# A change to a kernel

A Trainium2 kernel in Tile. Each change is traced through the code before it is run; then its result is given, and at the end why.

## The inputs

From the reference program:

~~~python
D_MODEL = 1024
BATCH = 1
SEQ = 512
DEPTH = 1
DEC_BATCH = 8
DEC_SEQ = 4
PAST_LEN = 2048
PAGE_SIZE = 128
D_ATT = D_MODEL // 2
D_SSM = D_MODEL - D_ATT
HEAD_DIM = 64
N_HEADS = D_ATT // HEAD_DIM
SSM_GROUP = 16
N_SSM_GROUPS = D_SSM // SSM_GROUP
SSM_STATE = 64
BRANCHES = ((128, 1), (512, 4), (2048, 16))
W_MAX = max(w for w, _ in BRANCHES)
N_BUCKETS = 32
MAX_DISTANCE = W_MAX
D_FF = ((8 * D_MODEL // 3 + 127) // 128) * 128
D_PLE = 256
D_IN = 3 * D_ATT + D_SSM
BLOCK_Q = 128
EPS = 1e-6
NEG = -1e30
kernel_name = 'hybrid_dilated_attn_s5_decoder_step'
_drawn_inputs = setup_inputs
def setup_inputs(seed: int = 0) -> dict:
    key = jax.random.key(seed)
    ks = iter(jax.random.split(key, 40))
    f32 = jnp.float32
    def nrm(shape, scale):
        return scale * jax.random.normal(next(ks), shape, f32)
    def gain(shape):
        return 1.0 + 0.05 * jax.random.normal(next(ks), shape, f32)
    cache_len = min(W_MAX, PAST_LEN)
    G, N, I = N_SSM_GROUPS, SSM_STATE, SSM_GROUP
    return {
        'x_prompt': nrm((BATCH, SEQ, D_MODEL), 1.0),
        'x_sample': nrm((DEC_BATCH, DEC_SEQ, D_MODEL), 1.0),
        'p_prompt': nrm((DEPTH, BATCH, SEQ, D_PLE), 1.0),
        'p_sample': nrm((DEPTH, DEC_BATCH, DEC_SEQ, D_PLE), 1.0),
        'cache_k': nrm((DEPTH, DEC_BATCH, cache_len, N_HEADS, HEAD_DIM), 1.0),
        'cache_v': nrm((DEPTH, DEC_BATCH, cache_len, N_HEADS, HEAD_DIM), 1.0),
        'state_ssm_re': nrm((DEPTH, DEC_BATCH, G, N), 0.1),
        'state_ssm_im': nrm((DEPTH, DEC_BATCH, G, N), 0.1),
        'rel_bias': nrm((N_BUCKETS, N_HEADS), 0.5),
        'w_in': nrm((DEPTH, D_MODEL, D_IN), D_MODEL ** -0.5),
        'w_out': nrm((DEPTH, D_MODEL, D_MODEL), D_MODEL ** -0.5),
        'norm_mix': gain((DEPTH, D_MODEL)),
        'norm_att_out': gain((DEPTH, D_ATT)),
        'norm_ssm_out': gain((DEPTH, D_SSM)),
        'norm_ffn': gain((DEPTH, 2, D_MODEL)),
        'ffn_w_gate': nrm((DEPTH, 2, D_MODEL, D_FF), D_MODEL ** -0.5),
        'ffn_w_up': nrm((DEPTH, 2, D_MODEL, D_FF), D_MODEL ** -0.5),
        'ffn_w_down': nrm((DEPTH, 2, D_FF, D_MODEL), D_FF ** -0.5),
        'ssm_a_re': -0.5 * jnp.exp(nrm((DEPTH, G, N), 0.02)),
        'ssm_a_im': jnp.pi * jnp.arange(N, dtype=f32)[None, None, :] + nrm((DEPTH, G, N), 0.02),
        'ssm_log_dt': jax.random.uniform(next(ks), (DEPTH, G), f32, math.log(1e-3), math.log(1e-1)),
        'ssm_b_re': nrm((DEPTH, G, N, I), (2 * I) ** -0.5),
        'ssm_b_im': nrm((DEPTH, G, N, I), (2 * I) ** -0.5),
        'ssm_c_re': nrm((DEPTH, G, I, N), (2 * N) ** -0.5),
        'ssm_c_im': nrm((DEPTH, G, I, N), (2 * N) ** -0.5),
        'ssm_d': nrm((DEPTH, D_SSM), 1.0),
        'w_glu': nrm((DEPTH, D_SSM, D_SSM), D_SSM ** -0.5),
        'b_glu': nrm((DEPTH, D_SSM), 0.01),
        'norm_ple': gain((DEPTH, D_MODEL)),
        'w_ple_gate': nrm((DEPTH, D_MODEL, D_MODEL), D_MODEL ** -0.5),
        'w_ple_proj': nrm((DEPTH, D_PLE, D_MODEL), D_PLE ** -0.5),
        'norm_final': gain((D_MODEL,)),
    }
def setup_inputs(seed=0):
    import zlib
    import numpy as np
    out = dict(_drawn_inputs(seed))
    spreads = {}
    factors = {'ssm_a_re': 17.137, 'b_glu': 24.797, 'norm_ple': 8.0}
    for name, (base, spread) in spreads.items():
        noise = np.random.default_rng([zlib.crc32(name.encode()), seed]).standard_normal(out[name].shape)
        drawn = base * np.exp(spread * noise) if base else spread * noise
        out[name] = __import__('jax').numpy.asarray(drawn.astype(out[name].dtype))
    for name, factor in factors.items():
        out[name] = (out[name] * factor).astype(out[name].dtype)
    return out
~~~

## The kernel

This version passes the check below. Parts that the changes do not touch are left out, as marked.

~~~python
import math
from contextlib import ExitStack
import numpy as np
import concourse.bass as bass
import concourse.tile as tile
from concourse import mybir
from concourse.masks import make_identity
from concourse._compat import with_exitstack
F32 = mybir.dt.float32
F32R = mybir.dt.float32r
I32 = mybir.dt.int32
AF = mybir.ActivationFunctionType
ALU = mybir.AluOpType
AX = mybir.AxisListType
P = 128
D = 1024
KB = D // P
S = 512
DB, DS = 8, 4
NS = DB * DS
NT = S + NS
HT = NT // 2
FF = 2816
FB = FF // P
DA = 512
HB = DA // P
NH, HD = 8, 64
G, N, I = 32, 64, 16
T = 8
NC = S // T
CC = NC + 2 * DB
CY = NC + DB
PAST = 2048
EPS = 1e-6
NEG = -1e30
BRANCHES = ((128, 1), (512, 4), (2048, 16))
NBUCK = 32
NFAR = 96
# ... lines 39 to 46 stand in the diff
    large = np.minimum(exact + (ratio * (NBUCK - exact)).astype(np.int64), NBUCK - 1)
    return np.where(dist < exact, dist, large)
def _shape_constants():
    oh = np.zeros((NBUCK + 1, OHC), np.float32)
    def put(cols, dist, branches):
        dist = np.asarray(dist, np.int64)
        cnt = np.zeros(dist.shape, np.int64)
        for b in branches:
            w, d = BRANCHES[b]
            cnt += (dist >= 0) & (dist <= w) & (dist % d == 0)
# ... lines 57 to 67 left out
    for t in range(DS):
        put(OHB + t * P + p, P + t - p, (0,))
        bt = np.arange(NS)
# ... lines 71 to 80 left out
def decoder_step(ctx: ExitStack, tc: tile.TileContext, a: dict, o: list):
    nc = tc.nc
    V, A, PE, SP, Q = nc.vector, nc.scalar, nc.tensor, nc.sync, nc.gpsimd
    def dram(t, off, dims):
        return bass.AP(tensor=t.tensor, offset=t.offset + off, ap=dims)
    base = ctx.enter_context(tc.tile_pool(name="base", bufs=1))
    wpool = ctx.enter_context(tc.tile_pool(name="wpool", bufs=1))
    small = ctx.enter_context(tc.tile_pool(name="small", bufs=2))
    dpool = ctx.enter_context(tc.tile_pool(name="dpool", bufs=1, space=bass.MemoryType.DRAM))
    def sb(pool, shape, name, dt=F32, **kw):
        return pool.tile(shape, dt, name=name, **kw)
    qD = dpool.tile([NS, DA], F32, name="qD")
    btD = dpool.tile([NH, P, 641], F32, name="btD")
    rvD = dpool.tile([NH, 640], F32, name="rvD")
    pD = dpool.tile([8, P, 512], F32, name="pD")
    coD = dpool.tile([8, P, 576], F32, name="coD")
    mD = dpool.tile([P, G, P], F32, name="mD")
    tabD = dpool.tile([4, P, 512], F32, name="tabD")
    ident = sb(base, [P, P], "ident")
# ... lines 100 to 106 left out
    gains = sb(base, [P, 6, KB], "gains")
    x = sb(base, [P, KB, NT], "x")
    xh = [sb(base, [P, HB, NT], f"xh{i}", F32R) for i in range(2)]
    xl = [sb(base, [P, HB, NT], f"xl{i}", F32R) for i in range(2)]
# ... lines 111 to 113 left out
    bglu = sb(base, [P, HB], "bglu")
    dsk = sb(base, [P, HB], "dsk")
    bfar = sb(base, [P, NH], "bfar")
    bnear = sb(base, [P, NH], "bnear")
    bb1 = sb(base, [P, DS, NH], "bb1")
    bnew = sb(base, [NS, DB, DS, NH], "bnew")
    h0 = sb(base, [P, 2, DB, 16], "h0")
    hA = sb(base, [P, 2, DB, 16], "hA")
    r8 = sb(base, [P, 16], "r8")
    hfin = sb(base, [P, 2, 16], "hfin")
    hs = sb(base, [P, 2, DB, 16], "hs")
    wlist, wsplit = [], []
    def wplan(src, nk):
        wlist.append((src, nk))
# ... lines 128 to 134 stand in the diff
            lo = wpool.tile([P, 8, P], F32R, name="wlo", bufs=WB)
            V.tensor_tensor(lo[:, :nk, :], raw[:, :nk, :], hi[:, :nk, :].bitcast(F32), ALU.subtract)
            wsplit.append((hi, lo))
    wused = [0]
    def wtile():
        while len(wsplit) < WB - 1:
            n = len(wsplit)
            wemit()
            if len(wsplit) == n:
                break
        w = wsplit.pop(0)
        wused[0] += 1
        return w
    def wsrc(w, ncol, k0, nk, c0):
        return dram(w, k0 * P * ncol + c0, [[ncol, P], [P * ncol, nk], [1, P]])
    def mm3(ps, w, k, zh, zl, first, last):
        hi, lo = w
        for n, (wt, z) in enumerate(((hi, zh), (hi, zl), (lo, zh))):
            for h in range(2):
                PE.matmul(ps[:, h, :HT], wt[:, k, :], z[:, h * HT:(h + 1) * HT],
                          start=first and n == 0, stop=last and n == 2)
    def xk(k):
        return xh[k // HB][:, k % HB, :], xl[k // HB][:, k % HB, :]
    def v2(ap):
        return ap.rearrange("p (h n) -> p h n", h=2)
# ... lines 160 to 174 left out
    class Stat:
        def __init__(self, n):
            self.n = n
            self.acc = sb(small, [P, NT], "sacc", bufs=2)
            self.k = 0
        def add(self, src):
            if self.k == 0:
                A.activation(self.acc, src, AF.Square)
            else:
                sq = tmp()
                A.activation(sq, src, AF.Square)
                V.tensor_add(self.acc, self.acc, sq)
            self.k += 1
        def finish(self):
            pt = psm()
            for i in range(4):
                PE.matmul(pt[:, i:i + 1], self.acc[:, i * P:(i + 1) * P], ones[:, 0:1], start=True, stop=True)
            PE.matmul(pt[:NS, 4:5], self.acc[:, S:], ones[:, 0:1], start=True, stop=True)
            ms = sb(small, [P, 4, 5], "ms")
            V.memset(ms[:, 0, 4:5], 1.0)
            V.tensor_scalar(ms[:, 0, 0:4], pt[:, 0:4], 1.0 / self.n, EPS, ALU.mult, ALU.add)
            V.tensor_scalar(ms[:NS, 0, 4:5], pt[:NS, 4:5], 1.0 / self.n, EPS, ALU.mult, ALU.add)
            rsqrt_small(ms[:, 0, :], ms[:, 1, :], ms[:, 2, :], ms[:, 3, :])
            pb = psm2()
            for i in range(5):
                w = P if i < 4 else NS
                dg = sb(small, [P, P], "diag", bufs=2)
                V.tensor_scalar(dg[:w, :w], ident[:w, :w], ms[:w, 3, i:i + 1], None, ALU.mult)
                PE.matmul(flat(pb)[:, i * P:i * P + w], ones[:w, :], dg[:w, :w], start=True, stop=True)
            rb = sb(small, [P, NT], "rstd", bufs=2)
            A.copy(rb, flat(pb)[:, :NT])
            return rb
# ... lines 207 to 215 left out
    def split_gain(src, g, hi, lo):
        A.activation(hi, src, AF.Copy, scale=g)
        V.scalar_tensor_tensor(lo, src, g, hi.bitcast(F32), ALU.mult, ALU.subtract)
    def split(src, hi, lo):
        A.copy(hi, src)
        V.tensor_tensor(lo, src, hi.bitcast(F32), ALU.subtract)
    cur = {}
    def tmp():
        return cur["s2"].tile([P, NT], F32, name="s2", tag="s2")
    def s2(shape, name, dt=F32):
        return cur["s2"].tile(shape, dt, name=name, tag="s2")
    def psm(shape=None, name="sm"):
        return cur["sm"].tile(shape or [P, 512], F32, name=name, tag="sm")
    def psm2():
        return cur["acc"].tile([P, 2, 512], F32, name="acc", tag="acc")
    acc = psm2
    def phase(st, n_acc, n_sm, n_s2):
        cur["acc"] = st.enter_context(tc.tile_pool(name="psA", bufs=n_acc, space=bass.MemoryType.PSUM))
        cur["sm"] = st.enter_context(tc.tile_pool(name="psS", bufs=n_sm, space=bass.MemoryType.PSUM))
        cur["s2"] = st.enter_context(tc.tile_pool(name="tmps", bufs=n_s2))
    FG = ((0, 11), (11, 11))
    def ffn_plan(idx):
        wg, wu, wd = (a[n][0, idx] for n in ("ffn_w_gate", "ffn_w_up", "ffn_w_down"))
        for f0, nf in FG:
            for f in range(nf):
                for w in (wg, wu):
                    wplan(wsrc(w, FF, 0, KB, (f0 + f) * P), KB)
            n1 = (nf + 1) // 2
            for m in range(KB):
# ... lines 245 to 265 stand in the diff
                split(u1, hh[:, f, :], hl[:, f, :])
                some_copy()
                work()
            n1 = (nf + 1) // 2
            for m in range(KB):
                ps = acc()
                for k0, nk in ((0, n1), (n1, nf - n1)):
                    w = wtile()
                    for k in range(nk):
                        kk = k0 + k
                        mm3(ps, w, k, hh[:, kk, :], hl[:, kk, :], kk == 0, kk == nf - 1)
                V.scalar_tensor_tensor(v2(x[:, m, :]), ps[:, :, :HT], 0.5, v2(x[:, m, :]), ALU.mult, ALU.add)
# ... lines 278 to 281 left out
    def next_norm(gidx, st):
        def f(m):
            st.add(x[:, m, :])
            zh, zl = xk(m)
            split_gain(x[:, m, :], gains[:, gidx, m:m + 1], zh, zl)
        return f
    class Lazy:
        def __init__(self, st):
            self.st, self.v = st, None
        def __call__(self):
            if self.v is None:
                self.v = self.st.finish()
            return self.v
    ffn_plan(0)
    for m in (0, 1, 2, 3, 12, 13, 14, 15, 4, 5, 6, 7, 8, 9, 10, 11):
        wplan(wsrc(a["w_in"][0], 2048, 0, KB, m * P), KB)
# ... lines 298 to 304 stand in the diff
        wplan(wsrc(a["w_ple_proj"][0], D, 0, 2, m * P), 2)
        wplan(wsrc(a["w_ple_gate"][0], D, 0, KB, m * P), KB)
    def setup(pool, s4):
        V.tensor_reduce(sel_h, ident.rearrange("p (x h) -> p h x", h=NH), AX.X, ALU.add)
        V.tensor_reduce(sel_t, ident.rearrange("p (t x) -> p t x", x=NH), AX.X, ALU.add)
        V.tensor_reduce(sel_i, ident.rearrange("p (g i) -> p i g", i=I), AX.X, ALU.add)
        oh = sb(pool, [NBUCK + 1, OHC], "oh")
        Q.dma_start(oh, a["const_oh"])
        bm = sb(pool, [NS, DB], "bm")
        Q.dma_start(bm, a["const_bm"])
        rel = sb(pool, [NBUCK + 1, NH], "rel")
        V.memset(rel, 1.0)
        Q.dma_start(rel[:NBUCK, :], a["rel_bias"])
        ps = psm()
# ... lines 319 to 332 left out
        for c0, n in ((0, 512), (512, 128)):
# ... lines 334 to 347 left out
        ps = psm()
# ... lines 349 to 392 left out
        sh, ch = col(), col()
        V.scalar_tensor_tensor(e1, zi, -1.0, zi, ALU.mult, ALU.max)
        A.activation(sh, zi, AF.Sin, scale=0.5)
        A.activation(ch, e1, AF.Sin, scale=-0.5, bias=halfpi)
        uc, us = col(), col()
# ... lines 398 to 410 left out
        def cmul(xr, xi, ar, ai, br, bi, t1, t2, neg_im=False):
# ... lines 412 to 459 left out
        for c4 in range(4):
# ... lines 461 to 487 left out
        for c4 in range(4):
# ... lines 489 to 515 left out
        for _ in range(3):
# ... lines 517 to 526 left out
        for hf in range(2):
            r_ = slice(8 * hf, 8 * hf + 8)
            tab = [s2([P, 8, NC], "tab") for _ in range(2)]
            t1, t2 = s2([P, 8, 32], "tt"), s2([P, 8, 32], "tt")
# ... lines 531 to 534 left out
            for k in (1, 2, 4, 8, 16, 32):
# ... lines 536 to 538 left out
                br, bi = (tab[i][:, :, k:k + 1].to_broadcast([P, 8, n]) for i in range(2))
# ... lines 540 to 550 left out
        t1, t2 = s2([P, DB, 16], "ht"), s2([P, DB, 16], "ht")
# ... lines 552 to 554 left out
    with ExitStack() as st:
# ... lines 556 to 564 left out
        ps = psm()
# ... lines 566 to 570 left out
        for i in range(5):
            w = P if i < 4 else NS
            for hf in range(2):
                xt = s2([P, 512], "xt")
                src = a["x_prompt"] if i < 4 else a["x_sample"]
# ... lines 576 to 579 left out
                dst = x[:, 4 * hf:4 * hf + 4, i * P:i * P + w]
                if n % 2:
                    V.tensor_copy(dst, ps[:, :, :w])
                else:
                    A.copy(dst, ps[:, :, :w])
                n += 1
        st0 = Stat(D)
        f = next_norm(0, st0)
        for m in range(KB):
            f(m)
        gen = setup(spool, None)
        def work():
            next(gen, None)
        st1 = Stat(D)
        r0 = Lazy(st0)
        ffn(0, hpool, r0, next_norm(1, st1), work)
        for _ in gen:
# ... lines 597 to 607 stand in the diff
        vt = sb(big, [P, 4, DA], "vt")
# ... lines 609 to 657 stand in the diff
                    for g in range(4):
# ... lines 659 to 679 stand in the diff
                cr, ci = tab[0][:, r_, :], tab[1][:, r_, :]
                V.tensor_tensor(t1, pss[0][:, :, :NC], cr, ALU.mult)
                V.tensor_tensor(t2, pss[1][:, :, :NC], ci, ALU.mult)
                V.tensor_tensor(gs[0][:, r_, :], t1, t2, ALU.add)
                V.tensor_tensor(t1, pss[1][:, :, :NC], cr, ALU.mult)
                V.tensor_tensor(t2, pss[0][:, :, :NC], ci, ALU.mult)
                V.tensor_tensor(gs[1][:, r_, :], t1, t2, ALU.subtract)
                for i in range(2):
# ... lines 688 to 701 stand in the diff
                V.tensor_copy(hfin[:, i, R_], H[i][:, :, NC])
                V.memset(H[i][:, :, 0], 0.0)
                V.tensor_copy(H[i][:, :, NC:CY], h0[:, i, :, R_].rearrange("p b r -> p r b"))
            yield
# ... lines 706 to 718 stand in the diff
                        PE.matmul(pss[gp][:, r, :], UC[:, 8 * bl + 2 * r + gp, 0:CY], mm[:, 2 * r + gp, :],
                                  start=True, stop=False)
# ... lines 721 to 733 stand in the diff
                        PE.transpose(ps[:, t, :], ys[:, 4 * th + t].rearrange("c g o -> c (g o)"), ident[:CY, :CY])
                    A.copy(z[:, :S].rearrange("p (c t) -> p t c", t=T)[:, 4 * th:4 * th + 4, :], ps[:, :, :NC])
# ... lines 736 to 844 stand in the diff
                for m in range(4):
# ... lines 846 to 868 stand in the diff
            V.tensor_tensor(mx[:NFAR], mx[:NFAR], fs(0, NFAR), ALU.max)
# ... lines 870 to 876 stand in the diff
            pm = psm()
# ... lines 878 to 904 stand in the diff
                PE.matmul(po[32 * b4:32 * b4 + 32, :], sc[:, 2, b4], vb[b4], start=True, stop=False)
            for b4 in range(4):
                PE.matmul(po[32 * b4:32 * b4 + 32, :], sc[:NS, 3, b4], vs, start=False, stop=False)
            for fi_, (src, np_, pz_) in enumerate(((far, NFAR, pz0), (near, P, pz1))):
# ... lines 909 to 947 stand in the diff
        for i in range(2):
            PE.transpose(ps[:, P * (i + 1):P * (i + 2)], hs[:, i].rearrange("p b r -> p (b r)"), ident)
        so = s2([P, 3 * P], "so")
        A.copy(so[:32, :P], ps[:32, :P])
        A.copy(so[:, P:], ps[:, P:3 * P])
        for i in range(2):
            SP.dma_start(dram(o[4 + i], 0, [[P, 16], [1, P]]), so[16 * i:16 * i + 16, :P])
            SP.dma_start(dram(o[8 + i], 0, [[P, P], [1, P]]), so[:, P * (i + 1):P * (i + 2)])
    with ExitStack() as st:
        phase(st, 3, 2, 8)
        st3 = Stat(D)
        with ExitStack() as st_h:
            hpool = st_h.enter_context(tc.tile_pool(name="hpool2", bufs=1))
# ... lines 961 to 967 left out
        for i in range(5):
            w = P if i < 4 else NS
            pt = s2([P, 256], "pt")
            src = a["p_prompt"] if i < 4 else a["p_sample"]
# ... lines 972 to 982 left out
        for m in range(KB):
# ... lines 984 to 987 left out
            pg = acc()
# ... lines 989 to 1008 left out
        ms = sb(small, [P, 4, 5], "ms")
# ... lines 1010 to 1028 left out
        with tc.manual_schedule(engines=ENG):
# ... lines 1030 to 1044 left out
~~~

## The check

Each version is built for the chip and then run in the instruction-level simulator with its race detector on. The run must end, and the outputs must be finite and agree with the reference within bounds. A version can fail by a data race, a semaphore race, a deadlock, NaN or inf, wrong values, a read of memory that it has not written, or a refusal by the build. The simulator fills memory that was never written with NaN and refuses most reads of bytes that still belong to an earlier tile. Tile gives a tile its slot at its first write; tiles of one tag take their slots in the order in which the code first writes them, while other ready work may be reordered; a deadlock over slots is found when the kernel is built.

## Change 1, to the kernel above

~~~diff
--- before.py
+++ after.py
@@ -39,8 +39,10 @@
 OHF, OHN, OHB, OHW, OHP = 0, 96, 224, 736, 864
 OHC = OHP + 640
 WB = 3
+RB = 3
 TS = True
 ENG = {mybir.EngineType.SP}
+MIX = {mybir.EngineType.PE, mybir.EngineType.Pool, mybir.EngineType.DVE, mybir.EngineType.Activation}
 def _bucket(dist):
     exact = NBUCK // 2
     ratio = np.log(np.maximum(dist, 1) / exact) / np.log(2048 / exact)
@@ -128,7 +130,7 @@
     def wemit():
         if len(wsplit) + wused[0] < len(wlist):
             src, nk = wlist[len(wsplit) + wused[0]]
-            raw = wpool.tile([P, 8, P], F32, name="raw", bufs=4)
+            raw = wpool.tile([P, 8, P], F32, name="raw", bufs=RB)
             SP.dma_start(raw[:, :nk, :], src)
             hi = wpool.tile([P, 8, P], F32R, name="whi", bufs=WB)
             A.copy(hi[:, :nk, :], raw[:, :nk, :])
@@ -245,21 +247,22 @@
                 for k0, nk in ((0, n1), (n1, nf - n1)):
                     wplan(wsrc(wd, D, f0 + k0, nk, m * P), nk)
     def ffn(idx, hpool, rstd, after_x, work):
+        KO = list(range(KB)) if idx == 0 else [4, 5, 6, 7, 0, 1, 2, 3]
         for gi, (f0, nf) in enumerate(FG):
             hh = sb(hpool, [P, nf, NT], "hh", F32R, bufs=1)
             hl = sb(hpool, [P, nf, NT], "hl", F32R, bufs=1)
             for f in range(nf):
                 pg = acc()
                 w = wtile()
-                for k in range(KB):
-                    mm3(pg, w, k, *xk(k), k == 0, k == KB - 1)
+                for k in KO:
+                    mm3(pg, w, k, *xk(k), k == KO[0], k == KO[-1])
                 g1 = tmp()
                 V.tensor_tensor(v2(g1), pg[:, :, :HT], v2(rstd()), ALU.mult)
                 A.activation(g1, g1, AF.Silu)
                 pu = acc()
                 w = wtile()
-                for k in range(KB):
-                    mm3(pu, w, k, *xk(k), k == 0, k == KB - 1)
+                for k in KO:
+                    mm3(pu, w, k, *xk(k), k == KO[0], k == KO[-1])
                 u1 = tmp()
                 V.tensor_tensor(v2(u1), pu[:, :, :HT], v2(rstd()), ALU.mult)
                 V.tensor_tensor(u1, u1, g1, ALU.mult)
@@ -298,7 +301,7 @@
     for m in range(4):
         wplan(wsrc(a["w_glu"][0], DA, 0, 4, m * P), 4)
     for half in (1, 0):
-        for m in range(KB):
+        for m in range(KB) if half else (4, 5, 6, 7, 0, 1, 2, 3):
             wplan(wsrc(a["w_out"][0], D, 4 * half, 4, m * P), 4)
     ffn_plan(1)
     for m in range(KB):
@@ -597,11 +600,15 @@
             pass
     st2 = Stat(D)
     with ExitStack() as st:
-        phase(st, 2, 4, 12)
+        st.enter_context(tc.manual_schedule(engines=MIX))
+        phase(st, 2, 4, 6)
         big = st.enter_context(tc.tile_pool(name="big", bufs=1))
         s4p = st.enter_context(tc.tile_pool(name="s4p", bufs=6))
         f5p = st.enter_context(tc.tile_pool(name="f5p", bufs=2))
+        sp5 = st.enter_context(tc.tile_pool(name="sp5", bufs=7))
         s4 = lambda shape, name: s4p.tile(shape, F32, name=name, tag="s4")
+        kq = s4
+        s5 = lambda shape, name: sp5.tile(shape, F32, name=name, tag="s5")
         rstd = Lazy(st1)
         qT = sb(big, [P, HB, NT], "qT")
         kT = sb(big, [P, HB, NT], "kT")
@@ -609,49 +616,59 @@
         vs = sb(big, [NS, DA], "vs")
         qbd = sb(big, [P, HB, DB, 8], "qbd")
         V.memset(qbd, 0.0)
-        def proj(m):
+        f2 = lambda t: t.rearrange("p a b -> p (a b)")
+        def proj():
             ps = acc()
             w = wtile()
             for k in range(KB):
                 mm3(ps, w, k, *xk(k), k == 0, k == KB - 1)
             return ps
-        for m in range(4):
-            ps = proj(m)
+        def cmul_(xr, xi, ar, ai, br, bi, t1, t2):
+            V.tensor_tensor(t1, ar, br, ALU.mult)
+            V.tensor_tensor(t2, ai, bi, ALU.mult)
+            V.tensor_tensor(xr, t1, t2, ALU.subtract)
+            V.tensor_tensor(t1, ar, bi, ALU.mult)
+            V.tensor_tensor(t2, ai, br, ALU.mult)
+            V.tensor_tensor(xi, t1, t2, ALU.add)
+        def q_tile(m):
+            ps = proj()
             V.scalar_tensor_tensor(v2(qT[:, m, :]), ps[:, :, :HT], 0.125, v2(rstd()), ALU.mult, ALU.mult)
-        pq = psm([NS, 512])
-        for m in range(4):
-            PE.transpose(pq[:, m * P:(m + 1) * P], qT[:, m, S:], ident)
-        qs = s2([NS, 512], "qs")
-        A.copy(qs, pq)
-        SP.dma_start(qD, qs)
-        for e in range(2):
-            pr = slice(64 * e, 64 * e + 64)
-            A.copy(qbd[pr, :, :, 4 * e:4 * e + 4], qT[pr, :, S:].rearrange("p m (b t) -> p m b t", b=DB))
+        def q_rows():
+            pq = psm([NS, 512])
+            for m in range(4):
+                PE.transpose(pq[:, m * P:(m + 1) * P], qT[:, m, S:], ident)
+            qs = s2([NS, 512], "qs")
+            A.copy(qs, pq)
+            Q.dma_start(qD, qs)
+            for e in range(2):
+                pr = slice(64 * e, 64 * e + 64)
+                A.copy(qbd[pr, :, :, 4 * e:4 * e + 4], qT[pr, :, S:].rearrange("p m (b t) -> p m b t", b=DB))
+        us = {}
         zt = {}
+        def u_tile(hf, bl):
+            if bl == 0:
+                u = us[hf] = f5p.tile([P, 2, T, CC], F32, name="u", tag="u")
+                V.memset(u[:, :, 4:8, NC:CY], 0.0)
+                V.memset(u[:, :, 0:4, CY:], 0.0)
+            ps = proj()
+            ub = us[hf][:, bl]
+            for h in range(2):
+                n0, n1 = h * HT, min((h + 1) * HT, S)
+                V.tensor_tensor(ub[:, :, n0 // T:n1 // T].rearrange("p s c -> p c s"),
+                                ps[:, h, :n1 - n0].rearrange("p (c s) -> p c s", s=T),
+                                rstd()[:, n0:n1].rearrange("p (c s) -> p c s", s=T), ALU.mult)
+            for s0, c0 in ((0, NC), (4, CY)):
+                V.tensor_tensor(ub[:, s0:s0 + 4, c0:c0 + DB].rearrange("p s c -> p c s"),
+                                ps[:, 1, S - HT:HT].rearrange("p (c s) -> p c s", s=DS),
+                                rstd()[:, S:].rearrange("p (c s) -> p c s", s=DS), ALU.mult)
         def s5_half(hf):
-            u = f5p.tile([P, 2, T, CC], F32, name="u", tag="u")
-            V.memset(u[:, :, 4:8, NC:CY], 0.0)
-            V.memset(u[:, :, 0:4, CY:], 0.0)
-            for bl in range(2):
-                ps = proj(12 + 2 * hf + bl)
-                ub = u[:, bl]
-                for h in range(2):
-                    n0, n1 = h * HT, min((h + 1) * HT, S)
-                    V.tensor_tensor(ub[:, :, n0 // T:n1 // T].rearrange("p s c -> p c s"),
-                                    ps[:, h, :n1 - n0].rearrange("p (c s) -> p c s", s=T),
-                                    rstd()[:, n0:n1].rearrange("p (c s) -> p c s", s=T), ALU.mult)
-                for s0, c0 in ((0, NC), (4, CY)):
-                    V.tensor_tensor(ub[:, s0:s0 + 4, c0:c0 + DB].rearrange("p s c -> p c s"),
-                                    ps[:, 1, S - HT:HT].rearrange("p (c s) -> p c s", s=DS),
-                                    rstd()[:, S:].rearrange("p (c s) -> p c s", s=DS), ALU.mult)
-            yield
             UC = f5p.tile([P, 16, CC], F32, name="UC", tag="UC")
             for bl in range(2):
                 U = s4([CC, 8, T, I], "U")
                 for sh in range(2):
                     ps = psm([CC, 4, P])
                     for kk in range(4):
-                        PE.transpose(ps[:, kk, :], u[:, bl, 7 - (4 * sh + kk), :], ident)
+                        PE.transpose(ps[:, kk, :], us[hf][:, bl, 7 - (4 * sh + kk), :], ident)
                     A.copy(U[:, :, 4 * sh:4 * sh + 4, :], ps.rearrange("c k (g i) -> c g k i", i=I))
                 for gh in range(2):
                     ps = psm([P, 4, CC])
@@ -659,21 +676,21 @@
                         PE.transpose(ps[:, g, :], U[:, 4 * gh + g].rearrange("c k i -> c (k i)"), ident[:CC, :CC])
                     A.copy(UC[:, 8 * bl + 4 * gh:8 * bl + 4 * gh + 4, :], ps)
                 yield
-            tab = [s2([P, 8, NC], "tab") for _ in range(2)]
+            tab = [s5([P, 8, NC], "tab") for _ in range(2)]
             for i in range(2):
-                SP.dma_start(tab[i].rearrange("p a b -> p (a b)"), tabD[2 * hf + i])
-            gs = [s2([P, 8, NC], "gs") for _ in range(2)]
+                Q.dma_start(f2(tab[i]), tabD[2 * hf + i])
+            gs = [s5([P, 8, NC], "gs") for _ in range(2)]
             for qd in range(2):
                 c4 = 2 * hf + qd
-                pc = [s2([P, 4, 2, N], "pc") for _ in range(2)]
                 pss = []
                 for i in range(2):
-                    SP.dma_start(pc[i].rearrange("p a b c -> p (a b c)"), pD[2 * c4 + i])
+                    pc = s5([P, 4, 2, N], "pc")
+                    Q.dma_start(pc.rearrange("p a b c -> p (a b c)"), pD[2 * c4 + i])
                     ps = psm([P, 4, CC])
                     pss.append(ps)
                     for r in range(4):
                         for gp in range(2):
-                            PE.matmul(ps[64 * gp:64 * gp + 64, r, :], pc[i][:, r, gp, :],
+                            PE.matmul(ps[64 * gp:64 * gp + 64, r, :], pc[:, r, gp, :],
                                       UC[:, 8 * qd + 2 * r + gp, :], start=True, stop=True)
                 r_ = slice(4 * qd, 4 * qd + 4)
                 t1, t2 = s2([P, 4, NC], "rt"), s2([P, 4, NC], "rt")
@@ -688,14 +705,13 @@
                     V.tensor_tensor(hs[:, i, :, 4 * c4:4 * c4 + 4], pss[i][:, :, CY:].rearrange("p r b -> p b r"),
                                     hA[:, i, :, 4 * c4:4 * c4 + 4], ALU.add)
                 yield
-            dk = s2([P, 8, NC], "dk")
+            dk = s5([P, 8, NC], "dk")
             R_ = slice(8 * hf, 8 * hf + 8)
             V.tensor_copy(dk, r8[:, R_][:, :, None].to_broadcast([P, 8, NC]))
             V.memset(dk[:, :, 0], 0.0)
-            f2 = lambda t: t.rearrange("p a b -> p (a b)")
             for i in range(2):
                 V.tensor_tensor_scan(f2(gs[i]), f2(dk), f2(gs[i]), 0.0, ALU.mult, ALU.add)
-            H = [s2([P, 8, CY + 2], "H") for _ in range(2)]
+            H = [s5([P, 8, CY + 2], "H") for _ in range(2)]
             t1, t2 = s2([P, 8, NC], "rt"), s2([P, 8, NC], "rt")
             cmul_(H[0][:, :, 1:NC + 1], H[1][:, :, 1:NC + 1], gs[0], gs[1], tab[0], tab[1], t1, t2)
             for i in range(2):
@@ -706,13 +722,11 @@
             for bl in range(2):
                 prb = 2 * hf + bl
                 ys = s4([CY, T, 8, I], "ys")
-                om = []
+                om = s4([P, 2, 4, T * I], "om")
                 for i in range(2):
-                    t_ = s2([P, 4, T * I], "om")
-                    SP.dma_start(t_, coD[2 * prb + i].rearrange("p (r l) -> p r l", r=4)[:, :, I:])
-                    om.append(t_)
+                    Q.dma_start(om[:, i], coD[2 * prb + i].rearrange("p (r l) -> p r l", r=4)[:, :, I:])
                 mm = s4([P, 8, P], "mm")
-                SP.dma_start(mm.rearrange("p g o -> p (g o)"), dram(mD, prb * 8 * P, [[G * P, P], [1, 8 * P]]))
+                Q.dma_start(f2(mm), dram(mD, prb * 8 * P, [[G * P, P], [1, 8 * P]]))
                 pss = [psm([CY, 4, P]) for _ in range(2)]
                 for r in range(4):
                     for gp in range(2):
@@ -721,13 +735,14 @@
                     for i in range(2):
                         for gp in range(2):
                             pr = slice(64 * gp, 64 * gp + 64)
-                            PE.matmul(pss[gp][:, r, :], H[i][pr, 4 * bl + r, 0:CY], om[i][pr, r, :],
+                            PE.matmul(pss[gp][:, r, :], H[i][pr, 4 * bl + r, 0:CY], om[pr, i, r, :],
                                       start=False, stop=i == 1)
                 for gp in range(2):
                     A.activation(ys.rearrange("c t (r g) o -> c g r t o", g=2)[:, gp],
                                  pss[gp].rearrange("c r (t o) -> c r t o", o=I), AF.Gelu_apprx_tanh)
-                z = s2([P, NT], "z")
-                zt[prb] = z
+                if bl == 0:
+                    zt[hf] = f5p.tile([P, 2, NT], F32, name="z", tag="u")
+                z = zt[hf][:, bl, :]
                 for th in range(2):
                     ps = psm([P, 4, CY])
                     for t in range(4):
@@ -736,109 +751,101 @@
                     if th == 0:
                         A.copy(z[:, S:].rearrange("p (b t) -> p t b", t=DS), ps[:, :, NC:])
                 yield
-        def cmul_(xr, xi, ar, ai, br, bi, t1, t2):
-            V.tensor_tensor(t1, ar, br, ALU.mult)
-            V.tensor_tensor(t2, ai, bi, ALU.mult)
-            V.tensor_tensor(xr, t1, t2, ALU.subtract)
-            V.tensor_tensor(t1, ar, bi, ALU.mult)
-            V.tensor_tensor(t2, ai, br, ALU.mult)
-            V.tensor_tensor(xi, t1, t2, ALU.add)
-        gA, gB = s5_half(0), s5_half(1)
-        next(gA)
-        next(gB)
-        for _ in gA:
-            pass
-        def rows_out(get, dst, keep):
-            for i in range(5):
-                w = P if i < 4 else NS
-                ps = psm([P, 512])
-                for m in range(4):
-                    PE.transpose(ps[:w, m * P:(m + 1) * P], get(m)[:, i * P:i * P + w], ident)
-                t_ = keep(i)
-                A.copy(t_, ps[:w, :])
-                if i < 4:
-                    SP.dma_start(dram(dst[0], i * P * DA, [[DA, w], [1, DA]]), t_)
-                else:
-                    SP.dma_start(dram(dst[1], 2044 * DA, [[PAST * DA, DB], [DA, DS], [1, DA]]), t_)
-        for m in range(4):
-            ps = proj(4 + m)
+        scs = [sb(big, [P, 4, 4, 32], f"sc{i}") for i in range(2)]
+        def k_tile(m):
+            ps = proj()
             V.tensor_tensor(v2(kT[:, m, :]), ps[:, :, :HT], v2(rstd()), ALU.mult)
-        rows_out(lambda m: kT[:, m, :], (o[2], o[6]), lambda i: s2([P if i < 4 else NS, 512], "ko"))
-        for _ in gB:
-            pass
-        vT = []
-        for m in range(4):
-            ps = proj(8 + m)
+        def rows(src, dst):
+            ps = psm([P, 4, P])
+            for i in range(4):
+                PE.transpose(ps[:, i, :], src[:, i * P:(i + 1) * P], ident)
+            A.copy(dst, ps)
+        def k_rows(m):
+            t_ = s2([P, 4, P], "ko")
+            rows(kT[:, m, :], t_)
+            SP.dma_start(dram(o[2], m * P, [[DA, P], [P * DA, 4], [1, P]]), t_)
+            if m == 3:
+                ps = psm([NS, 512])
+                for j in range(4):
+                    PE.transpose(ps[:, j * P:(j + 1) * P], kT[:, j, S:], ident)
+                t_ = s2([NS, 512], "ks")
+                A.copy(t_, ps)
+                SP.dma_start(dram(o[6], 2044 * DA, [[PAST * DA, DB], [DA, DS], [1, DA]]), t_)
+                for gr in range(2):
+                    pw = [psm([NS, 4, 16], "pw") for _ in range(2)]
+                    for h in range(NH):
+                        pr = slice(64 * (h % 2), 64 * (h % 2) + 64)
+                        PE.matmul(pw[h % 2][:, h // 2, :], kT[pr, h // 2, S:], qT[pr, h // 2, S + 16 * gr:S + 16 * gr + 16],
+                                  start=True, stop=True)
+                    for e in range(2):
+                        V.tensor_tensor(scs[gr][:NS, 3].rearrange("p b (t h) -> p (b t) h", h=NH)[:, :, e::2],
+                                        pw[e].rearrange("p h t -> p t h"),
+                                        bnew[:, 4 * gr:4 * gr + 4].rearrange("p b t h -> p (b t) h")[:, :, e::2], ALU.add)
+        def v_tile(m):
+            ps = proj()
             t_ = tmp()
             V.tensor_tensor(v2(t_), ps[:, :, :HT], v2(rstd()), ALU.mult)
-            vT.append(t_)
-        rows_out(lambda m: vT[m], (o[3], o[7]), lambda i: vt[:, i, :] if i < 4 else vs)
-        ssm_st = Stat(DA)
-        for kb in range(4):
-            split(zt[kb], xh[0][:, kb, :], xl[0][:, kb, :])
-        for m in range(4):
-            ps = acc()
-            w = wtile()
-            for k in range(4):
-                mm3(ps, w, k, xh[0][:, k, :], xl[0][:, k, :], k == 0, k == 3)
-            sg = tmp()
-            A.activation(v2(sg), ps[:, :, :HT], AF.Sigmoid, bias=bglu[:, m:m + 1])
-            V.tensor_tensor(sg, sg, zt[m], ALU.mult)
-            ssm_st.add(sg)
-            split_gain(sg, gains[:, 4, 4 + m:5 + m], xh[1][:, m, :], xl[1][:, m, :])
-        att = [s2([P, NT], "att") for _ in range(4)]
-        for hp in range(4):
-            po = psm([P, 512], "po")
-            bt = []
-            for e in range(2):
-                t_ = s2([P, 512], "bt")
-                SP.dma_start(t_, dram(btD, (2 * hp + e) * P * 641 + 127, [[640, P], [1, 512]]))
-                bt.append(t_)
-            for i in range(4):
-                w = (i + 1) * P
-                pts = []
+            rows(t_, vt[:, :, m * P:(m + 1) * P])
+            ps = psm([NS, P])
+            PE.transpose(ps, t_[:, S:], ident)
+            A.copy(vs[:, m * P:(m + 1) * P], ps)
+            if m == 3:
+                SP.dma_start(dram(o[3], 0, [[DA, P], [P * DA, 4], [1, DA]]), vt)
+                SP.dma_start(dram(o[7], 2044 * DA, [[PAST * DA, DB], [DA, DS], [1, DA]]), vs)
+        att = qT
+        def attention():
+            for hp in range(4):
+                bt = []
                 for e in range(2):
-                    pr = slice(64 * e, 64 * e + 64)
-                    ps = psm()
-                    PE.matmul(ps[:, :w], qT[pr, hp, i * P:(i + 1) * P], kT[pr, hp, 0:w], start=True, stop=True)
-                    L = s2([P, 512], "L")
-                    mn = sb(small, [P, 4], "mn", bufs=4)
-                    V.tensor_tensor_reduce(L[:, :w], ps[:, :w], bt[e][:, 512 - w:], -1.0, 3e38, ALU.add, ALU.min,
-                                           mn[:, 0:1])
-                    A.activation(L[:, :w], L[:, :w], AF.Exp, scale=-1.0, bias=mn[:, 0:1], accum_out=mn[:, 1:2])
-                    V.reciprocal(mn[:, 2:3], mn[:, 1:2])
-                    V.tensor_scalar(L[:, :w], L[:, :w], mn[:, 2:3], None, ALU.mult)
-                    ps = psm()
+                    t_ = s5([P, 512], "bt")
+                    Q.dma_start(t_, dram(btD, (2 * hp + e) * P * 641 + 127, [[640, P], [1, 512]]))
+                    bt.append(t_)
+                for i in range(4):
+                    w = (i + 1) * P
+                    pts = []
+                    for e in range(2):
+                        pr = slice(64 * e, 64 * e + 64)
+                        ps = psm()
+                        PE.matmul(ps[:, :w], qT[pr, hp, i * P:(i + 1) * P], kT[pr, hp, 0:w], start=True, stop=True)
+                        L = s5([P, 512], "L")
+                        mn = sb(small, [P, 4], "mn", bufs=4)
+                        V.tensor_tensor_reduce(L[:, :w], ps[:, :w], bt[e][:, 512 - w:], -1.0, 3e38, ALU.add, ALU.min,
+                                               mn[:, 0:1])
+                        A.activation(L[:, :w], L[:, :w], AF.Exp, scale=-1.0, bias=mn[:, 0:1], accum_out=mn[:, 1:2])
+                        V.reciprocal(mn[:, 2:3], mn[:, 1:2])
+                        V.tensor_scalar(L[:, :w], L[:, :w], mn[:, 2:3], None, ALU.mult)
+                        ps = psm()
+                        for j in range(i + 1):
+                            PE.transpose(ps[:, j * P:(j + 1) * P], L[:, j * P:(j + 1) * P], ident)
+                        pt = s5([P, 512], "pt")
+                        A.copy(pt[:, :w], ps[:, :w])
+                        pts.append(pt)
+                    po = psm([P, P], "po")
                     for j in range(i + 1):
-                        PE.transpose(ps[:, j * P:(j + 1) * P], L[:, j * P:(j + 1) * P], ident)
-                    pt = s2([P, 512], "pt")
-                    A.copy(pt[:, :w], ps[:, :w])
-                    pts.append(pt)
-                for j in range(i + 1):
-                    for e in range(2):
-                        h = 2 * hp + e
-                        PE.matmul(po[64 * e:64 * e + 64, i * P:(i + 1) * P], vt[:, j, h * HD:(h + 1) * HD],
-                                  pts[e][:, j * P:(j + 1) * P], start=j == 0, stop=j == i)
-            A.copy(att[hp][:, :S], po)
+                        for e in range(2):
+                            h = 2 * hp + e
+                            PE.matmul(po[64 * e:64 * e + 64, :], vt[:, j, h * HD:(h + 1) * HD],
+                                      pts[e][:, j * P:(j + 1) * P], start=j == 0, stop=j == i)
+                    A.copy(att[:, hp, i * P:(i + 1) * P], po)
+                    yield
         ck, cv = a["cache_k"], a["cache_v"]
         def far(src, b, j0, n=2):
             return dram(src, (b * PAST + j0) * DA, [[16 * DA, NFAR], [1, n * DA]])
         def near(src, b, j0, n=2):
             return dram(src, (b * PAST + 1536 + j0) * DA, [[4 * DA, P], [1, n * DA]])
-        for gr in range(2):
-            sc = s2([P, 4, 4, 32], "sc")
-            pb1 = psm([P, 4, NH, DS], "pb1")
-            for b4 in range(4):
-                b = 4 * gr + b4
+        def sample_scores():
+            for b in range(DB):
+                sc, b4 = scs[b // 4], b % 4
                 for jh in range(2):
-                    qb = s4([P, 2 * DA], "qb")
-                    SP.dma_start(qb, dram(qD, (b * DS + 2 * jh) * DA, [[0, P], [1, 2 * DA]]))
+                    qb = kq([P, 2 * DA], "qb")
+                    Q.dma_start(qb, dram(qD, (b * DS + 2 * jh) * DA, [[0, P], [1, 2 * DA]]))
                     for fi_, (src, np_) in enumerate(((far, NFAR), (near, P))):
-                        kk = s4([P, 2 * DA], "kk")
+                        kk = kq([P, 2 * DA], "kk")
                         SP.dma_start(kk[:np_, :], src(ck, b, 2 * jh))
                         V.tensor_tensor(kk[:np_, :], kk[:np_, :], qb[:np_, :], ALU.mult)
                         V.tensor_reduce(sc[:np_, fi_, b4, 16 * jh:16 * jh + 16],
                                         kk[:np_, :].rearrange("p (x d) -> p x d", d=HD), AX.X, ALU.add)
+                    yield
                 kb1 = s2([P, 512], "kb1")
                 SP.dma_start(kb1, dram(ck, (b * PAST + 1920) * DA, [[DA, P], [1, DA]]))
                 ps = psm()
@@ -846,23 +853,17 @@
                     PE.transpose(ps[:, m * P:(m + 1) * P], kb1[:, m * P:(m + 1) * P], ident)
                 kt1 = s2([P, 4, P], "kt1")
                 A.copy(kt1, ps.rearrange("p (m k) -> p m k", m=4))
+                pb1 = psm([P, NH, DS], "pb1")
                 for m in range(4):
-                    PE.matmul(pb1[:, b4, 2 * m:2 * m + 2, :], kt1[:, m, :], qbd[:, m, b, :], start=True, stop=True)
-            pw = [psm([NS, 4, 16], "pw") for _ in range(2)]
-            for h in range(NH):
-                pr = slice(64 * (h % 2), 64 * (h % 2) + 64)
-                PE.matmul(pw[h % 2][:, h // 2, :], kT[pr, h // 2, S:], qT[pr, h // 2, S + 16 * gr:S + 16 * gr + 16],
-                          start=True, stop=True)
+                    PE.matmul(pb1[:, 2 * m:2 * m + 2, :], kt1[:, m, :], qbd[:, m, b, :], start=True, stop=True)
+                V.tensor_tensor(sc[:, 2, b4].rearrange("p (t h) -> p t h", h=NH), pb1.rearrange("p h t -> p t h"),
+                                bb1, ALU.add)
+        def sample_out(gr):
+            sc = scs[gr]
             s3 = lambda i, n=P: sc[:n, i].rearrange("p b (t h) -> p (b t) h", h=NH)
             bq = lambda t, n: t[:n, None, :].to_broadcast([n, 16, NH])
             V.tensor_tensor(s3(0, NFAR), s3(0, NFAR), bq(bfar, NFAR), ALU.add)
             V.tensor_tensor(s3(1), s3(1), bq(bnear, P), ALU.add)
-            for b4 in range(4):
-                V.tensor_tensor(sc[:, 2, b4].rearrange("p (t h) -> p t h", h=NH), pb1[:, b4].rearrange("p h t -> p t h"),
-                                bb1, ALU.add)
-            for e in range(2):
-                V.tensor_tensor(s3(3, NS)[:, :, e::2], pw[e].rearrange("p h t -> p t h"),
-                                bnew[:, 4 * gr:4 * gr + 4].rearrange("p b t h -> p (b t) h")[:, :, e::2], ALU.add)
             fs = lambda i, n=P: sc[:n, i].rearrange("p b x -> p (b x)")
             mx = s2([P, P], "mx")
             V.tensor_tensor(mx, fs(1), fs(2), ALU.max)
@@ -870,7 +871,7 @@
             V.tensor_tensor(mx[:NS], mx[:NS], fs(3, NS), ALU.max)
             ps = psm()
             PE.transpose(ps[:, :P], mx, ident)
-            m1 = sb(small, [P, 4], "mn", bufs=4)
+            m1 = sb(small, [P, 4], "m1", bufs=2)
             V.tensor_reduce(m1[:, 0:1], ps[:, :P], AX.X, ALU.max)
             dg = sb(small, [P, P], "diag", bufs=2)
             V.tensor_scalar(dg, ident, m1[:, 0:1], None, ALU.mult)
@@ -878,27 +879,29 @@
             PE.matmul(pm[:, :P], ones, dg, start=True, stop=True)
             for i, n_ in ((0, NFAR), (1, P), (2, P), (3, NS)):
                 V.tensor_tensor(fs(i, n_), fs(i, n_), pm[:n_, :P], ALU.subtract)
+            yield
             pz0 = s4([P, 4, 160], "pz0")
             pz1 = s4([P, 4, 160], "pz1")
             V.memset(pz0, 0.0)
             V.memset(pz1, 0.0)
             dv = lambda t, n: t[:n].rearrange("p b (t x) -> p b t x", x=40)[:, :, :, 0:8]
-            A.activation(dv(pz0, NFAR), sc[:NFAR, 0].rearrange("p b (t h) -> p b t h", h=NH), AF.Exp)
-            A.activation(dv(pz1, P), sc[:, 1].rearrange("p b (t h) -> p b t h", h=NH), AF.Exp)
+            s4v = lambda i, n=P: sc[:n, i].rearrange("p b (t h) -> p b t h", h=NH)
+            A.activation(dv(pz0, NFAR), s4v(0, NFAR), AF.Exp)
+            A.activation(dv(pz1, P), s4v(1), AF.Exp)
             A.activation(fs(2), fs(2), AF.Exp)
             A.activation(fs(3, NS), fs(3, NS), AF.Exp)
             su = s2([P, 4, 4, 8], "su")
-            s4v = lambda i, n=P: sc[:n, i].rearrange("p b (t h) -> p b t h", h=NH)
             V.tensor_tensor(su, s4v(2), dv(pz1, P), ALU.add)
             V.tensor_tensor(su[:NFAR], su[:NFAR], dv(pz0, NFAR), ALU.add)
             V.tensor_tensor(su[:NS], su[:NS], s4v(3, NS), ALU.add)
             ps = psm()
             PE.matmul(ps[:, 0:1], su.rearrange("p b t h -> p (b t h)"), ones[:, 0:1], start=True, stop=True)
             V.reciprocal(m1[:, 1:2], ps[:, 0:1])
+            yield
             po = psm([P, 512], "po")
             vb = []
             for b4 in range(4):
-                t_ = s2([P, 512], "vb")
+                t_ = kq([P, 512], "vb")
                 SP.dma_start(t_, dram(cv, ((4 * gr + b4) * PAST + 1920) * DA, [[DA, P], [1, DA]]))
                 vb.append(t_)
             for b4 in range(4):
@@ -909,39 +912,94 @@
                 for jh in range(2):
                     vv = []
                     for b4 in range(4):
-                        t_ = s4([P, 2, DA], "vv")
-                        SP.dma_start(t_[:np_].rearrange("p a b -> p (a b)"), src(cv, 4 * gr + b4, 2 * jh))
+                        t_ = kq([P, 2, DA], "vv")
+                        SP.dma_start(f2(t_[:np_]), src(cv, 4 * gr + b4, 2 * jh))
                         vv.append(t_)
                     for j in range(2):
                         for b4 in range(4):
                             c = 32 * (2 * jh + j)
                             PE.matmul(po[32 * b4:32 * b4 + 32, :], pz_[:np_, b4, c:c + 32], vv[b4][:np_, j, :],
                                       start=False, stop=fi_ == 1 and jh == 1 and j == 1)
+                    yield
             rv = s2([P, NH, HD], "rvv")
             V.scalar_tensor_tensor(rv, po.rearrange("p (h d) -> p h d", d=HD), m1[:, 1:2],
                                    sel_h[:, :, None].to_broadcast([P, NH, HD]), ALU.mult, ALU.mult)
             pf = psm([P, 4, 16], "pf")
             for m in range(4):
                 PE.matmul(pf[:, m, :], rv[:, 2 * m:2 * m + 2, :].rearrange("p h d -> p (h d)"), sel_t, start=True, stop=True)
-            for m in range(4):
-                V.tensor_copy(att[m][:, S + 16 * gr:S + 16 * gr + 16], pf[:, m, :])
-        rs_s = ssm_st.finish()
+            V.tensor_copy(att[:, :, S + 16 * gr:S + 16 * gr + 16], pf)
+            yield
+        ssm_st = Stat(DA)
+        def z_split(kb):
+            split(zt[kb // 2][:, kb % 2, :], xh[0][:, kb, :], xl[0][:, kb, :])
+        def glu(m):
+            ps = acc()
+            w = wtile()
+            for k in range(4):
+                mm3(ps, w, k, xh[0][:, k, :], xl[0][:, k, :], k == 0, k == 3)
+            sg = tmp()
+            A.activation(v2(sg), ps[:, :, :HT], AF.Sigmoid, bias=bglu[:, m:m + 1])
+            V.tensor_tensor(sg, sg, zt[m // 2][:, m % 2, :], ALU.mult)
+            ssm_st.add(sg)
+            split_gain(sg, gains[:, 4, 4 + m:5 + m], xh[1][:, m, :], xl[1][:, m, :])
+        rs = {}
+        def out_tile(half, m):
+            ps = acc()
+            w = wtile()
+            for k in range(4):
+                mm3(ps, w, k, xh[half][:, k, :], xl[half][:, k, :], k == 0, k == 3)
+            t_ = tmp()
+            V.tensor_tensor(v2(t_), ps[:, :, :HT], v2(rs[half]()), ALU.mult)
+            V.tensor_tensor(x[:, m, :], x[:, m, :], t_, ALU.add)
+        def run(*gens):
+            for g_ in gens:
+                next(g_, None)
+        SQ, SA, SB, AT = sample_scores(), s5_half(0), s5_half(1), attention()
+        OG = [sample_out(0), sample_out(1)]
+        for m in range(4):
+            q_tile(m)
+        q_rows()
+        u_tile(0, 0)
+        u_tile(0, 1)
+        run(SQ)
+        run(SA, SA)
+        u_tile(1, 0)
+        run(SQ, SA)
+        u_tile(1, 1)
+        run(SQ, SA)
+        run(SB, SB)
+        for m in range(4):
+            k_tile(m)
+            k_rows(m)
+            run(SQ, SA, SB)
+        for m in range(4):
+            v_tile(m)
+            run(SQ, SQ, SA, SB)
+        for m in range(4):
+            z_split(m)
+        for m in range(4):
+            glu(m)
+            run(AT, SQ)
+        rs[1] = Lazy(ssm_st)
+        for m in range(KB):
+            out_tile(1, m)
+            run(AT, SQ, AT, OG[0])
+        for _ in SQ:
+            pass
+        for g_ in (AT, OG[0], OG[1]):
+            for _ in g_:
+                pass
         att_st = Stat(DA)
         for m in range(4):
-            att_st.add(att[m])
-            split_gain(att[m], gains[:, 4, m:m + 1], xh[0][:, m, :], xl[0][:, m, :])
-        rs_a = Lazy(att_st)
-        for half, rs in ((1, lambda: rs_s), (0, rs_a)):
-            for m in range(KB):
-                ps = acc()
-                w = wtile()
-                for k in range(4):
-                    mm3(ps, w, k, xh[half][:, k, :], xl[half][:, k, :], k == 0, k == 3)
-                t_ = tmp()
-                V.tensor_tensor(v2(t_), ps[:, :, :HT], v2(rs()), ALU.mult)
-                V.tensor_tensor(x[:, m, :], x[:, m, :], t_, ALU.add)
+            att_st.add(att[:, m, :])
+            split_gain(att[:, m, :], gains[:, 4, m:m + 1], xh[0][:, m, :], xl[0][:, m, :])
+        rs[0] = Lazy(att_st)
         f = next_norm(2, st2)
-        for m in range(KB):
+        for m in (4, 5, 6, 7, 0, 1, 2, 3):
+            out_tile(0, m)
+            if m >= 4:
+                f(m)
+        for m in range(4):
             f(m)
         ps = psm()
         PE.transpose(ps[:32, :P], hfin.rearrange("p i r -> p (i r)"), ident)
~~~

### Trace

1. The hunks, in order.
 - Constants: `RB = 3` and `MIX` (PE, Pool, DVE, Activation).
 - `wemit`: tag `raw` goes from 4 to 3 slots.
 - `ffn`: k order `KO`. `w_out` plan: m order 4..7, 0..3 for half 0.
 - Mixer phase: manual order on four engines, `tmps` 12 to 6 slots, new pool `sp5` with 7 slots, `kq = s4`.
 - `q_tile`, `q_rows`, `u_tile` split out; several DMAs move from `SP` to `Q`.
 - `s5_half`: tab, gs, pc, dk and H use tag s5; `om` is one s4 tile; z uses f5p tag "u".
 - `scs` in `big`; k and v rows are written per m; `att = qT`; po is [P, P] per i.
 - Scores, `sample_out`, `glu` and `out_tile` become an interleaved schedule; tag "m1" is new; norm 2 starts early for m >= 4.

2. Weight order. `wplan` for w_in is 0-3, 12-15, 4-7, 8-11. The calls are `q_tile` x4, `u_tile` (0,0),(0,1),(1,0),(1,1), `k_tile` x4, `v_tile` x4, then glu and `out_tile(1, 0..7)`, then `out_tile(0, ...)` over (4,5,6,7,0,1,2,3). `range(KB) if half else (4, ...)` gives the same order. Each pop meets its block. In ffn, w is indexed by k, and start and stop follow `KO[0]` and `KO[-1]`. Closed.

3. Weight slots under program order. `wtile` keeps two tiles before the pop, so emitting tile n+1 reuses the slot of n-2, whose matmuls stand earlier on PE. `raw` is read by the ACT copy and V subtract in the same `wemit`, so three slots cannot lock.

4. Does s5 with 7 slots lock? Number the `s5_half` calls 1 to 7.
 - SA1, SA2 use none. SA3: tab 2, pc 2, gs 2, so 6. SA4: tab 2, gs 2, pc 2, so 6.
 - k loop m=0, SA5: tab 2 + gs 2 + dk + H 2 = 7. Exactly full, and every earlier pc has been read. SB3 next: H_A 2, tab 2, pc 2, gs; gs[1] would be the eighth, but both pc were read by matmuls before `V.tensor_tensor(gs[0]...`, so slots are free.
 - m=1: SA6 reads H_A; SB4: H_A 2 + tab 2 + gs 2 + one pc = 7. The second pc waits for the first pc's matmuls, which precede it in the code: `for i` holds the DMA, then the PE loop. No cycle.
 - m=2: SA7 is the last H_A reader. SB5: tab 2 + gs 2 + dk + H_B 2 = 7.
 - m=3: SB6; v m=0: SB7. Attention starts afterwards: bt 2 + two L + two pt = 6.
 This depends on slots coming from a free pool rather than strict rotation; with free slots it closes, with nothing to spare.

5. s4 with 6 slots. A scores step uses qb and two kk. S5 stages 6 and 7 use ys, om, mm. `sample_out` holds pz0, pz1 across yields; its stage 3 adds four vb, making 6, and the four vv follow the PE reads of vb, which come earlier. `SQ` is done by then? Its 17th call ends b7. Calls before the out loop: 1 + 2 + 4 + 8 + 4 = 19. So `OG[0]` starts after all scores, and no qb or kk competes. vb at 2048 B and vv at 4096 B fit a 4096 B slot. SP's first writes of kk and vv keep the code's tile order.

6. s2 with 6 slots. The tiles held across a yield before (tab, gs, H, z) and the long-lived att and sc are all elsewhere now. Remaining peaks: t1 and t2; sg with sq; kb1 with kt1. None spans a yield.

7. f5p tag "u", 2 slots: u0, u1, z0, z1. u0 is last read in SA2, z0 is first written in SA6. u1 is last read in SB2, z1 is first written in SB6. z0 and z1 live until `glu(3)`. z is 4352 B, under u's 5120 B. z columns: th 0 and 1 cover `:S`, th 0 covers `S:`. u is filled by the memsets and the two (s0, c0) writes, as needed before SA1 and SB1.

8. PSUM: 2 acc tiles of two banks plus 4 sm banks = 8. In `q_tile(0)` ps is held while `finish` takes pb: two acc. `out_tile(1, 0)` and `out_tile(0, 4)` do the same. Sm: po of `sample_out` is held over yields, attention needs at most two at once, pf one. S5 holds pss 2 and frees them before the transposes. No lock.

9. `att = qT`: does the overwrite hit a pending read? Attention step (hp, i) reads `qT[pr, hp, i*P:(i+1)*P]` for both e, then writes exactly those columns. Later i read other columns. Columns `S:` are read by `q_rows` and by pw in `k_rows(3)`, and overwritten only at the end of `sample_out`. Closed.

10. Attention inputs. vt is filled by `rows(t_, vt[:, :, m*P:...])` for m 0..3, token block i in dim 1, matching `vt[:, j, h*HD...]`. AT first runs after `v_tile(3)`. po groups for e=0 and e=1 lie in quadrants 0-1 and 2-3, so the start bit of one does not clear the other; the Trainium skill's PSUM page places clearing per bank and quadrant. AT needs 16 steps and gets 4 + 16 calls.

11. xh and xl. `z_split` writes xh[0] after the last `proj`. `glu` reads xh[0] and writes xh[1]. `out_tile(1)` reads xh[1]. att goes to xh[0] after `glu`. In the last loop `f(4..7)` writes xh[1], which nobody reads any more, while `out_tile(0)` reads xh[0]; `f(0..3)` comes after. x[:, m] is final before each `f(m)`.

12. Stats. sacc has two slots, given at first write: st1, ssm_st, att_st, st2. `f(4)` writes st2 after `out_tile(0, 4)` has forced att_st's finish. rstd tiles: st1's is last read in `v_tile(3)`, rs[1]'s in `out_tile(1, 7)`. Tag m1 has two slots for OG[0], OG[1].

13. New shapes. `om[:, i]` is [P, 4, 128], source is 4 x (144-16). `om[pr, i, r, :]` starts on the same partition as H. `att[:, :, S+16*gr:...]` and pf are [P, 4, 16]. The o[2] pattern is [128, 4, 128] against ko. vs and ks are [32, 512]. `scs[gr][:NS, 3]` is written whole by e = 0, 1, rows 0-95 of field 0 and all of 1 and 2 by the scores. pb1's four matmuls touch disjoint columns and do not accumulate. All reads have writers.

14. Queue moves. `Q.dma_start(qD, qs)` and the qb reads both sit on Pool; that alone orders no completion, and Tile must wait on the semaphore. Tile derives that from accesses to the tensor, through the same `dram(qD, ...)` view, whatever the queue. The Q DMAs have no cast, and Pool touches no PSUM.

15. Space in bytes. base: x, xh, xl 52224, the other seen or named tiles about 5900. wpool 9 x 4096 = 36864. big 28672 + 4096 = 32768. s4p 24576. f5p 20480. sp5 7 x 2368 = 16576. tmps 6 x 2176 = 13056. small about 9984. Sum about 212430 against about 212,800 (about 208 KiB). Change against before: +4096 (scs) - 4096 (raw) + 29632 - 28416 + 64 = +1280. Lines 111 to 113 and rounding are unseen; the sum fits by a few hundred bytes if they are small. This stays a risk, not a finding.

16. Weighing. No certain fault appears. The riskiest new access is the s5 peak of 7, closed by the pc matmuls standing before the next first write, and `att = qT`, closed by the per-i read before write. The residual risks are the space margin and how manual order on four engines mixes with that of SP, which `ENG` orders too. The forecast is a pass.

Verdict before the run: it passes the check (chance of passing: 75 in 100).

### Result

The version passed the check.

## Why change 1 passed

A near version deadlocked:

~~~text
DeadlockException: Deadlock detected!
Tile ms_8415 (needed by I-8416, InstMemset from kernel.py::195) is waiting for a slot of tag 'ms' (without tag= or offset=, a tile's tag is its name) of pool 'small' (bufs=2); all of that tag's slots are held by ms_7025, ms_8014.
Tile om_5815 (needed by I-5816, InstDMACopy from kernel.py::725) is waiting for a slot of tag 's5' of pool 'sp5' (bufs=7); all of that tag's slots are held by H_5673, H_5674, gs_5689, gs_5690, om_5813, tab_5540, tab_5541.
If the tiles on a line above must be live at the same time, raise bufs= for their tag or give some of them another tag.
  line 1096, in kernel: run_tile(nc, args, outs)
[cut]
~~~

From that version to this one (the hunks that bear on the fault; 7 others are left out):

~~~diff
--- before.py
+++ after.py
@@ -661,7 +664,4 @@
         def s5_half(hf):
             UC = f5p.tile([P, 16, CC], F32, name="UC", tag="UC")
-            tab = [s5([P, 8, NC], "tab") for _ in range(2)]
-            for i in range(2):
-                Q.dma_start(f2(tab[i]), tabD[2 * hf + i])
             for bl in range(2):
                 U = s4([CC, 8, T, I], "U")
@@ -677,4 +677,7 @@
                     A.copy(UC[:, 8 * bl + 4 * gh:8 * bl + 4 * gh + 4, :], ps)
                 yield
+            tab = [s5([P, 8, NC], "tab") for _ in range(2)]
+            for i in range(2):
+                Q.dma_start(f2(tab[i]), tabD[2 * hf + i])
             gs = [s5([P, 8, NC], "gs") for _ in range(2)]
             for qd in range(2):
@@ -720,9 +723,7 @@
                 prb = 2 * hf + bl
                 ys = s4([CY, T, 8, I], "ys")
-                om = []
+                om = s4([P, 2, 4, T * I], "om")
                 for i in range(2):
-                    t_ = s5([P, 4, T * I], "om")
-                    Q.dma_start(t_, coD[2 * prb + i].rearrange("p (r l) -> p r l", r=4)[:, :, I:])
-                    om.append(t_)
+                    Q.dma_start(om[:, i], coD[2 * prb + i].rearrange("p (r l) -> p r l", r=4)[:, :, I:])
                 mm = s4([P, 8, P], "mm")
                 Q.dma_start(f2(mm), dram(mD, prb * 8 * P, [[G * P, P], [1, 8 * P]]))
@@ -735,5 +736,5 @@
                         for gp in range(2):
                             pr = slice(64 * gp, 64 * gp + 64)
-                            PE.matmul(pss[gp][:, r, :], H[i][pr, 4 * bl + r, 0:CY], om[i][pr, r, :],
+                            PE.matmul(pss[gp][:, r, :], H[i][pr, 4 * bl + r, 0:CY], om[pr, i, r, :],
                                       start=False, stop=i == 1)
                 for gp in range(2):
~~~

The tightest place is tag `s5` with 7 slots. The rule is the one given under the check: a tile takes its slot at first write, and tiles of one tag are first written in code order.

In the near version `om` was two `s5` tiles per call. Its message lists the holders `H_5673`, `H_5674`, `gs_5689`, `gs_5690`, `om_5813`, `tab_5540`, `tab_5541`. Within one half the code makes the gs tiles before H, yet the gs numbers here are above the H numbers, so the two pairs belong to different halves: half A's H, half B's tab and gs, and the first om. Half A's sixth call needs om_5815 as an eighth slot. Half A's H is released only after its seventh call's matmuls, which cannot run before its sixth call's. Half B's gs and tab are read last in its fifth call, later in the code. Nothing can release a slot.

Here `om = s4([P, 2, 4, T * I], "om")` takes one `s4` slot, and the matmul reads `om[pr, i, r, :]`. That `s5` demand is gone. The next peak is half B's fourth call: H 2, tab 2, gs 2, pc 1 make 7. The second `pc` waits for the first one's matmuls, which stand earlier inside `for i in range(2)`.

The near version also wrote tab before the U transposes, so it held two slots for longer. Moving tab alone would not remove this fault: half B's gs is already among the holders, so half B's tab would be held at that point in either place, and the second om would still be the eighth tile. The `ms` line is likely a consequence of the stuck `s5` tile; the message does not link them.

On a chip. No chip run of this version is shown, and a pass in the simulator leaves that open.

The trace in hindsight. Step 4 decided it: its count for SB4 is right, and step 1 records that `om` left for s4. Its "tab 2 + gs 2 + dk + H 2 = 7. Exactly full" is false. dk is last read by the scans before H[0] is written, and H[1]'s first write follows the last reads of tab and gs in `cmul_`. The live peak there is 5, and the same holds for its SB5 count, once half A's H is released. The true full point is SB4. More counts in step 4 are too high, without harm to its conclusion. In SA3 both pc are read before gs[0] is first written, as the step itself says for SB3, so the peak is 4 and not 6. In attention each L is last read by the transposes before its pt is first written, so bt 2, the first pt and the second L make 4 and not 6.

Step 12 names sacc, rstd and m1 but not `ms`, which the near message names.

Step 15's total rests on left-out lines and an estimate; the pass settles that the pools fit. Step 4's doubt about free slots against strict rotation is settled by the pass: in strict rotation SA4's second `pc` would be the eighth tile and need the slot of `tab[0]`, which SA5 still reads.

To carry over. When generators that share a slot tag are interleaved, count at each call the tiles still live from either generator plus every tile first written before the next release, and note which later call releases each.
